# A change to a kernel

A Trainium2 kernel in Tile for eight cores. Each change is traced through the code before it is run; then its result is given, and at the end why.

## The inputs

From the reference program:

~~~python
D_MODEL = 1024
BATCH = 1
SEQ = 512
DEPTH = 1
CHUNK = 64
LEFT_CHUNKS = 8
BAND = LEFT_CHUNKS + 1
N_HEADS = 16
HEAD_DIM = 64
D_ATTN = N_HEADS * HEAD_DIM
MAX_REL = 128
D_RNN = D_MODEL
N_RG_BLOCKS = 16
RG_BLOCK = D_RNN // N_RG_BLOCKS
CONV_W = 4
RG_C = 8.0
D_FF = ((8 * D_MODEL // 3 + 255) // 256) * 256
IN_COLS = 3 * D_ATTN + 2 * D_RNN + 2 * D_MODEL
EPS = 1e-6
NEG_INF = -1e30
kernel_name = "hybrid_chunked_attn_rglru_gated_block"
_drawn_inputs = setup_float32
def setup_float32(seed: int = 0) -> dict:
    key = jax.random.key(0)
    ks = jax.random.split(key, 20)
    L = DEPTH
    def nrm(k, shape, fan_in):
        return jax.random.normal(k, shape, jnp.float32) * (fan_in ** -0.5)
    x = jax.random.normal(ks[0], (BATCH, SEQ, D_MODEL), jnp.float32)
    norm_mix_g = 1.0 + 0.05 * jax.random.normal(ks[1], (L, D_MODEL), jnp.float32)
    w_in = nrm(ks[2], (L, D_MODEL, IN_COLS), D_MODEL)
    b_merge = 0.01 * jax.random.normal(ks[3], (L, 2 * D_MODEL), jnp.float32)
    rel_table = 0.5 * jax.random.normal(ks[4], (L, N_HEADS, 2 * MAX_REL + 1), jnp.float32)
    w_attn_out = nrm(ks[5], (L, D_ATTN, D_MODEL), D_ATTN)
    conv_w = nrm(ks[6], (L, CONV_W, D_RNN), CONV_W)
    conv_b = 0.01 * jax.random.normal(ks[7], (L, D_RNN), jnp.float32)
    w_rg_r = nrm(ks[8], (L, N_RG_BLOCKS, RG_BLOCK, RG_BLOCK), RG_BLOCK)
    b_rg_r = 0.01 * jax.random.normal(ks[9], (L, D_RNN), jnp.float32)
    w_rg_i = nrm(ks[10], (L, N_RG_BLOCKS, RG_BLOCK, RG_BLOCK), RG_BLOCK)
    b_rg_i = 0.01 * jax.random.normal(ks[11], (L, D_RNN), jnp.float32)
    u = jax.random.uniform(ks[12], (L, D_RNN), jnp.float32, 0.9, 0.999)
    a0 = u ** (1.0 / RG_C)
    rg_lambda = jnp.log(a0) - jnp.log1p(-a0)
    w_rnn_out = nrm(ks[13], (L, D_RNN, D_MODEL), D_RNN)
    w_o = nrm(ks[14], (L, D_MODEL, D_MODEL), D_MODEL)
    norm_ffn_g = 1.0 + 0.05 * jax.random.normal(ks[15], (L, D_MODEL), jnp.float32)
    w_ffn_in = nrm(ks[16], (L, D_MODEL, 2 * D_FF), D_MODEL)
    w_ffn_out = nrm(ks[17], (L, D_FF, D_MODEL), D_FF)
    final_norm_g = 1.0 + 0.05 * jax.random.normal(ks[18], (D_MODEL,), jnp.float32)
    return {"x": x, "norm_mix_g": norm_mix_g, "w_in": w_in, "b_merge": b_merge,
            "rel_table": rel_table, "w_attn_out": w_attn_out, "conv_w": conv_w,
            "conv_b": conv_b, "w_rg_r": w_rg_r, "b_rg_r": b_rg_r, "w_rg_i": w_rg_i,
            "b_rg_i": b_rg_i, "rg_lambda": rg_lambda, "w_rnn_out": w_rnn_out, "w_o": w_o,
            "norm_ffn_g": norm_ffn_g, "w_ffn_in": w_ffn_in, "w_ffn_out": w_ffn_out,
            "final_norm_g": final_norm_g}
def setup_float32(seed=0):
    import zlib
    import numpy as np
    out = dict(_drawn_inputs(seed))
    spreads = {}
    factors = {'norm_mix_g': 2.9,
     'b_merge': 25.827,
     'conv_b': 3.199,
     'b_rg_r': 38.212,
     'b_rg_i': 34.542,
     'norm_ffn_g': 4.39}
    for name, (base, spread) in spreads.items():
        noise = np.random.default_rng([zlib.crc32(name.encode()), seed]).standard_normal(out[name].shape)
        drawn = base * np.exp(spread * noise) if base else spread * noise
        out[name] = __import__('jax').numpy.asarray(drawn.astype(out[name].dtype))
    for name, factor in factors.items():
        out[name] = (out[name] * factor).astype(out[name].dtype)
    return out
def setup_inputs():
    return {k: jnp.asarray(v).astype(jnp.bfloat16) for k, v in setup_float32(0).items()}
~~~

## The kernel

This version passes the check below. Lines that stand in the diff are not repeated here, as marked.

~~~python
from concourse import mybir, bass
from concourse.masks import make_identity
AX = ("core_a", "core_b", "hbm")
def input_shard_spec():
    return {
        "rel_table": (None, AX, None),
        "w_attn_out": (None, None, AX),
# ... lines 8 to 14 stand in the diff
        "b_rg_i": (None, AX),
        "rg_lambda": (None, AX),
        "w_rg_r": (None, AX, None, None),
        "w_rg_i": (None, AX, None, None),
    }
def kernel(tc, ins, outs):
    nc = tc.nc
    bf = mybir.dt.bfloat16
    f32 = mybir.dt.float32
    ACT = mybir.ActivationFunctionType
    ALU = mybir.AluOpType
    AXX = mybir.AxisListType.X
    G = [list(range(8))]
    H = 2
    EPS = 1e-6
    out = outs[0][0]
    ds = bass.ds
    import contextlib
    es = contextlib.ExitStack()
    with es:
        sb = es.enter_context(tc.sbuf_pool(name="sb", bufs=1))
        wk = es.enter_context(tc.sbuf_pool(name="wk", bufs=2))
        dr = es.enter_context(tc.tile_pool(name="dr", bufs=1, space=bass.MemoryType.DRAM))
        ps = es.enter_context(tc.psum_pool(name="ps", bufs=1))
        def pmm(name, shape=None, dt=f32, tag="A", bufs=4):
            return ps.tile(shape or [128, 512], dt, name=name, tag=tag, bufs=bufs)
        def T(name, shape, dt=bf):
            return sb.tile(shape, dt, name=name)
        x_sb = T("x_sb", [128, 4, 1024])
        xown = T("xown", [128, 4, 128])
        w_seg = [T(f"w_seg{g}", [128, 8, 128]) for g in range(7)]
        w_ao = T("w_ao", [128, 8, 128])
        w_ro = T("w_ro", [128, 8, 128])
# ... lines 48 to 192 stand in the diff
                nc.tensor.matmul(p[:], w_seg[g][:, k, :], xnT[:, k, 256 * h:256 * h + 256], start=(k == 0), stop=(k == 7))
            return p
# ... lines 195 to 254 stand in the diff
                nk = 128 * (t + 1)
                po = pmm("po", [128, 128])
                for hd in range(2):
                    r = slice(64 * hd, 64 * hd + 64)
                    sc = pmm("sc", [128, 512], tag="S", bufs=2)
                    nc.tensor.matmul(sc[:, 0:nk], qT[r, 128 * t:128 * t + 128], kT[r, 0:nk], start=True, stop=True)
                    sn = wk.tile([128, 512], f32, name="sn")
                    nm = wk.tile([128, 1], f32, name="nm", bufs=4)
                    nc.vector.tensor_tensor_reduce(sn[:, 0:nk], sc[:, 0:nk], biasT[:, hd, 512 - nk:512], 1.0, 3.0e38, ALU.add, ALU.min, nm[:])
                    pe = wk.tile([128, 512], bf, name="pe", bufs=3)
                    rs = wk.tile([128, 1], f32, name="rs", bufs=4)
                    nc.scalar.activation(pe[:, 0:nk], sn[:, 0:nk], ACT.Exp, bias=nm[:], scale=-1.0, accum_out=rs[:])
                    nc.vector.reciprocal(rs[:], rs[:])
                    dg = wk.tile([128, 128], bf, name="dg", bufs=3)
                    nc.vector.tensor_scalar(dg[:], ident[:], rs[:], None, ALU.mult)
                    pT = pmm("pT", [128, 512])
                    for j in range(t + 1):
                        nc.tensor.matmul(pT[:, 128 * j:128 * j + 128], pe[:, 128 * j:128 * j + 128], dg[:], start=True, stop=True)
                    pb = wk.tile([128, 512], bf, name="pb", bufs=3)
                    if hd == 0:
                        nc.vector.tensor_copy(pb[:, 0:nk], pT[:, 0:nk])
                    else:
                        nc.scalar.activation(pb[:, 0:nk], pT[:, 0:nk], ACT.Identity)
# ... lines 278 to 286 stand in the diff
            inc = cc.remote_dma_broadcast_einops(dst, src, remote_sem=s, repeat=pat)
            cc.wait_inc(s, inc, acquire=[dst])
        def a2a(dst, src, pat):
            s = next(sem)
            inc = cc.remote_dma_broadcast_einops(dst, src, remote_sem=s, rearrange=pat)
            cc.wait_inc(s, inc, acquire=[dst])
# ... lines 293 to 372 stand in the diff
            nc.tensor.matmul(pst[:], selq[:].rearrange("p a b -> p (a b)"), ss[:], start=True, stop=True)
            mt = wk.tile([128, 1], f32, name="mt")
            nc.vector.tensor_scalar(mt[:], pst[:], 1.0 / 1024, EPS, ALU.mult, ALU.add)
            rt = wk.tile([128, 1], f32, name="rt")
            nc.gpsimd.tensor_tensor(rt[:], mt[:], mhalf[:, 0:1], ALU.pow)
# ... lines 378 to 420 stand in the diff
~~~

## The check

Each version is built for the chip and then run in the instruction-level simulator with its race detector on. The run must end, and the outputs must be finite and agree with the reference within bounds. A version can fail by a data race, a semaphore race, a deadlock, NaN or inf, wrong values, a read of memory that it has not written, or a refusal by the build. The simulator fills memory that was never written with NaN and refuses most reads of bytes that still belong to an earlier tile. Tile gives a tile its slot at its first write; tiles of one tag take their slots in the order in which the code first writes them, while other ready work may be reordered; a deadlock over slots is found when the kernel is built.

## Change 1, to the kernel above

~~~diff
--- before.py
+++ after.py
@@ -8,7 +8,7 @@
         "w_rnn_out": (None, None, AX),
         "w_o": (None, None, AX),
         "w_ffn_out": (None, AX, None),
-        "b_merge": (None, None),
+        "norm_ffn_g": (None, AX),
         "conv_w": (None, None, AX),
         "conv_b": (None, AX),
         "b_rg_r": (None, AX),
@@ -48,145 +48,204 @@
         w_oo = T("w_oo", [128, 8, 128])
         w_fi = T("w_fi", [128, 8, 2, 352])
         w_fo = T("w_fo", [128, 3, 1024])
-        vecs = T("vecs", [26, 128])
+        veca = T("veca", [9, 128])
+        vecb = T("vecb", [10, 128])
         padt = T("padt", [2, 640])
         hank = T("hank", [128, 2, 512])
         biasT = T("biasT", [128, 2, 512], f32)
         rgw = T("rgw", [128, 2, 128])
         fg = T("fg", [128, 256])
-        orall = [T(f"orall{h}", [128, 8, 2, 256]) for h in range(H)]
+        oall = [T(f"oall{h}", [128, 8, 256]) for h in range(H)]
+        rall = [T(f"rall{h}", [128, 8, 256]) for h in range(H)]
+        hres = [T(f"hres{h}", [128, 8, 32]) for h in range(H)]
         mall = [T(f"mall{h}", [128, 8, 256]) for h in range(H)]
         hall = [T(f"hall{h}", [128, 8, 256]) for h in range(H)]
         ssall = [T(f"ssall{h}", [128, 8, 2], f32) for h in range(H)]
-        prec = [T(f"prec{h}", [128, 2, 1024]) for h in range(H)]
+        prec = [T(f"prec{h}_{t}", [128, 1024]) for h in range(H) for t in range(2)]
         fin = [T(f"fin{h}", [128, 8, 256]) for h in range(H)]
-        pid = nc.sync.partition_id()
-        pid_v = nc.vector.partition_id()
         x2d = ins["x"][0]
         win = ins["w_in"][0].rearrange("(k p) n -> p k n", p=128)
-        for t in range(4):
+        def ld_x(t):
             nc.sync.dma_start(out=x_sb[:, t, :], in_=x2d[t * 128:(t + 1) * 128, :])
-        nc.scalar.dma_start(out=vecs[0:8, :], in_=ins["norm_mix_g"][0].rearrange("(k p) -> k p", p=128))
+        ld_x(0)
+        ld_x(1)
+        nc.scalar.dma_start(out=veca[0:8, :], in_=ins["norm_mix_g"][0].rearrange("(k p) -> k p", p=128))
+        nc.scalar.dma_start(out=veca[8:9, :], in_=ins["rg_lambda"][:, :])
         nc.scalar.dma_start(out=padt[:, 0:257], in_=ins["rel_table"][0])
-        nc.scalar.dma_start(out=vecs[8:16, :], in_=ins["norm_ffn_g"][0].rearrange("(k p) -> k p", p=128))
-        nc.scalar.dma_start(out=vecs[16:20, :], in_=ins["conv_w"][0])
-        nc.scalar.dma_start(out=vecs[20:21, :], in_=ins["conv_b"][:, :])
-        nc.scalar.dma_start(out=vecs[21:22, :], in_=ins["b_rg_r"][:, :])
-        nc.scalar.dma_start(out=vecs[22:23, :], in_=ins["b_rg_i"][:, :])
-        nc.scalar.dma_start(out=vecs[23:24, :], in_=ins["rg_lambda"][:, :])
-        for g in (0, 1, 2, 3):
+        pid = nc.sync.partition_id()
+        def ld_w(g):
             nc.sync.dma_start(out=w_seg[g][:], in_=win[:, :, ds(pid * 128 + g * 1024, 128)])
+        ld_w(0)
+        ld_w(1)
+        ld_x(2)
+        ld_x(3)
+        ld_w(2)
+        nc.sync.dma_start(out=vecb[0:4, :], in_=ins["conv_w"][0])
+        ld_w(3)
+        nc.sync.dma_start(out=vecb[4:5, :], in_=ins["conv_b"][:, :])
+        nc.sync.dma_start(out=vecb[5:6, :], in_=ins["b_rg_r"][:, :])
+        ld_w(4)
+        nc.sync.dma_start(out=vecb[6:7, :], in_=ins["b_rg_i"][:, :])
         bm = ins["b_merge"].rearrange("o (s c) -> (o s) c", s=2)
-        nc.sync.dma_start(out=vecs[24:26, :], in_=bm[:, ds(pid * 128, 128)])
-        for g in (4, 5, 6):
-            nc.sync.dma_start(out=w_seg[g][:], in_=win[:, :, ds(pid * 128 + g * 1024, 128)])
+        nc.sync.dma_start(out=vecb[7:9, :], in_=bm[:, ds(pid * 128, 128)])
+        nc.sync.dma_start(out=vecb[9:10, :], in_=ins["norm_ffn_g"][:, :])
         nc.gpsimd.memset(rgw[:], 0.0)
         for i, nm in enumerate(("w_rg_r", "w_rg_i")):
             for b in range(2):
                 nc.sync.dma_start(out=rgw[64 * b:64 * b + 64, i, 64 * b:64 * b + 64], in_=ins[nm][0, b])
-        nc.sync.dma_start(out=w_ao[:], in_=ins["w_attn_out"][0].rearrange("(k p) n -> p k n", p=128))
-        nc.sync.dma_start(out=w_ro[:], in_=ins["w_rnn_out"][0].rearrange("(k p) n -> p k n", p=128))
-        nc.sync.dma_start(out=w_oo[:], in_=ins["w_o"][0].rearrange("(k p) n -> p k n", p=128))
-        nc.sync.dma_start(out=xown[:], in_=x2d.rearrange("(t p) n -> p t n", p=128)[:, :, ds(pid * 128, 128)])
-        wfi = ins["w_ffn_in"][0].rearrange("(k p) n -> p k n", p=128)
-        for g in range(2):
-            nc.sync.dma_start(out=w_fi[:, :, g, :], in_=wfi[:, :, ds(pid * 352 + g * 2816, 352)])
-        wfo = ins["w_ffn_out"][0]
-        nc.sync.dma_start(out=w_fo[:, 0:2, :], in_=wfo[0:256, :].rearrange("(k p) n -> p k n", p=128))
-        nc.sync.dma_start(out=w_fo[0:96, 2, :], in_=wfo[256:352, :])
-        fgd = ins["final_norm_g"].rearrange("(q f) -> q f", q=4)
-        for q in range(4):
-            nc.sync.dma_start(out=fg[32 * q:32 * q + 32, :], in_=fgd[q:q + 1, :].broadcast_to([32, 256]))
+        ld_w(5)
+        ld_w(6)
+        def ld_tail():
+            nc.sync.dma_start(out=w_ao[:], in_=ins["w_attn_out"][0].rearrange("(k p) n -> p k n", p=128))
+            nc.sync.dma_start(out=w_ro[:], in_=ins["w_rnn_out"][0].rearrange("(k p) n -> p k n", p=128))
+            nc.sync.dma_start(out=w_oo[:], in_=ins["w_o"][0].rearrange("(k p) n -> p k n", p=128))
+            nc.sync.dma_start(out=xown[:], in_=x2d.rearrange("(t p) n -> p t n", p=128)[:, :, ds(pid * 128, 128)])
+            wfi = ins["w_ffn_in"][0].rearrange("(k p) n -> p k n", p=128)
+            for g in range(2):
+                nc.sync.dma_start(out=w_fi[:, :, g, :], in_=wfi[:, :, ds(pid * 352 + g * 2816, 352)])
+            wfo = ins["w_ffn_out"][0]
+            nc.sync.dma_start(out=w_fo[:, 0:2, :], in_=wfo[0:256, :].rearrange("(k p) n -> p k n", p=128))
+            nc.sync.dma_start(out=w_fo[0:96, 2, :], in_=wfo[256:352, :])
+            fgd = ins["final_norm_g"].rearrange("(q f) -> q f", q=4)
+            for q in range(4):
+                nc.sync.dma_start(out=fg[32 * q:32 * q + 32, :], in_=fgd[q:q + 1, :].broadcast_to([32, 256]))
         ident = T("ident", [128, 128])
         make_identity(nc, ident[:])
         onesb = T("onesb", [128, 128])
         nc.gpsimd.memset(onesb[:], 1.0)
         mhalf = T("mhalf", [128, 2], f32)
         nc.gpsimd.memset(mhalf[:], -0.5)
-        sel16 = T("sel16", [128, 16], f32)
-        nc.vector.tensor_reduce(sel16[:], ident[:].rearrange("x (r p) -> x p r", p=16), op=ALU.add, axis=AXX)
-        selt = T("selt", [128, 2, 32])
-        nc.gpsimd.memset(selt[:], 0.0)
-        for t in range(2):
-            nc.vector.tensor_copy(selt[:, t, 16 * t:16 * t + 16], sel16[:])
-        sel32 = T("sel32", [128, 32], f32)
-        nc.vector.tensor_reduce(sel32[:], ident[:].rearrange("x (r p) -> x p r", p=32), op=ALU.add, axis=AXX)
-        selq = T("selq", [128, 4, 32], f32)
-        for q in range(4):
-            nc.vector.tensor_copy(selq[:, q, :], sel32[:])
-        pv_ = pmm("pvec", [128, 1024], bf, tag="T", bufs=2)
-        nc.tensor.transpose(pv_[:, 0:26], vecs[:, :], ident[0:26, 0:26])
-        cols = T("cols", [128, 26], f32)
-        nc.vector.tensor_copy(cols[:], pv_[:, 0:26])
-        gmix = cols[:, 0:8]
-        gffn = cols[:, 8:16]
-        cw = cols[:, 16:20]
-        cb = cols[:, 20:21]
-        hcols = T("hcols", [128, 26], f32)
-        nc.vector.tensor_scalar(hcols[:], cols[:], 0.5, None, ALU.mult)
-        hbr, hbi = hcols[:, 21:22], hcols[:, 22:23]
-        hba, hbb = hcols[:, 24:25], hcols[:, 25:26]
-        lam = cols[:, 23:24]
+        warm = T("warm", [128, 1], f32)
+        nc.scalar.activation(warm[:], mhalf[:, 0:1], ACT.Square)
+        cola = T("cola", [128, 9], f32)
+        colb = T("colb", [128, 10], f32)
+        hcol = T("hcol", [128, 10], f32)
+        gmix = cola[:, 0:8]
+        lam = cola[:, 8:9]
+        cw = colb[:, 0:4]
+        cb = colb[:, 4:5]
+        hbr, hbi = hcol[:, 5:6], hcol[:, 6:7]
+        hba, hbb = hcol[:, 7:8], hcol[:, 8:9]
+        gffn = colb[:, 9:10]
+        cwd = T("cwd", [128, 4, 128])
         sp = T("sp", [128, 8], f32)
-        c_ = lambda i: sp[:, i:i + 1]
-        nc.vector.tensor_scalar(c_(0), lam, -1.0, None, ALU.mult)
-        nc.vector.tensor_tensor(c_(1), c_(0), lam, ALU.min)
-        nc.scalar.activation(c_(2), c_(1), ACT.Exp)
-        nc.vector.tensor_scalar(c_(3), c_(2), 1.0, None, ALU.add)
-        nc.scalar.activation(c_(4), c_(3), ACT.Ln)
-        nc.vector.tensor_scalar(c_(3), c_(3), -1.0, None, ALU.add)
-        nc.vector.tensor_scalar(c_(5), c_(3), 0.0, None, ALU.is_equal)
-        nc.vector.tensor_tensor(c_(4), c_(4), c_(5), ALU.add)
-        nc.vector.tensor_tensor(c_(3), c_(3), c_(5), ALU.add)
-        nc.vector.reciprocal(c_(3), c_(3))
-        nc.vector.tensor_tensor(c_(4), c_(4), c_(2), ALU.mult)
-        nc.vector.tensor_tensor(c_(4), c_(4), c_(3), ALU.mult)
-        nc.vector.tensor_scalar(c_(0), c_(0), 0.0, None, ALU.max)
-        nc.vector.tensor_tensor(c_(4), c_(4), c_(0), ALU.add)
         p4 = T("p4", [128, 1], f32)
         m4 = T("m4", [128, 1], f32)
-        nc.vector.tensor_scalar(p4[:], c_(4), 4.0, None, ALU.mult)
-        nc.vector.tensor_scalar(m4[:], c_(4), -4.0, None, ALU.mult)
-        nc.vector.tensor_copy(padt[:, 257:640], padt[:, 256:257].broadcast_to([2, 383]))
-        pad_d = dr.tile([2, 640], bf, name="pad_d")
-        nc.scalar.dma_start(out=pad_d[:, :], in_=padt[:])
-        hsrc = bass.AP(pad_d.tensor if hasattr(pad_d, "tensor") else pad_d, 1, [[1, 128], [640, 2], [1, 512]])
-        nc.scalar.dma_start(out=hank[:], in_=hsrc)
-        for hd in range(2):
-            nc.vector.tensor_scalar(biasT[:, hd, :], hank[:, hd, ::-1], -1.0, None, ALU.mult)
-            nc.vector.memset(biasT[0:64, hd, 448:512], 1.0e30)
+        def cols_a():
+            pv_ = pmm("pveca", [128, 1024], bf, tag="T", bufs=2)
+            nc.tensor.transpose(pv_[:, 0:9], veca[:, :], ident[0:9, 0:9])
+            nc.vector.tensor_copy(cola[:], pv_[:, 0:9])
+        def cols_b():
+            pv_ = pmm("pvecb", [128, 1024], bf, tag="T", bufs=2)
+            nc.tensor.transpose(pv_[:, 0:10], vecb[:, :], ident[0:10, 0:10])
+            nc.vector.tensor_copy(colb[:], pv_[:, 0:10])
+            nc.vector.tensor_scalar(hcol[:], colb[:], 0.5, None, ALU.mult)
+            for j in range(4):
+                nc.gpsimd.tensor_scalar(cwd[:, j, :], ident[:], cw[:, j:j + 1], None, ALU.mult)
+        def softplus():
+            c_ = lambda i: sp[:, i:i + 1]
+            nc.vector.tensor_scalar(c_(0), lam, -1.0, None, ALU.mult)
+            nc.vector.tensor_tensor(c_(1), c_(0), lam, ALU.min)
+            nc.scalar.activation(c_(2), c_(1), ACT.Exp)
+            nc.vector.tensor_scalar(c_(3), c_(2), 1.0, None, ALU.add)
+            nc.scalar.activation(c_(4), c_(3), ACT.Ln)
+            nc.vector.tensor_scalar(c_(3), c_(3), -1.0, None, ALU.add)
+            nc.vector.tensor_scalar(c_(5), c_(3), 0.0, None, ALU.is_equal)
+            nc.vector.tensor_tensor(c_(4), c_(4), c_(5), ALU.add)
+            nc.vector.tensor_tensor(c_(3), c_(3), c_(5), ALU.add)
+            nc.vector.reciprocal(c_(3), c_(3))
+            nc.vector.tensor_tensor(c_(4), c_(4), c_(2), ALU.mult)
+            nc.vector.tensor_tensor(c_(4), c_(4), c_(3), ALU.mult)
+            nc.vector.tensor_scalar(c_(0), c_(0), 0.0, None, ALU.max)
+            nc.vector.tensor_tensor(c_(4), c_(4), c_(0), ALU.add)
+            nc.vector.tensor_scalar(p4[:], c_(4), 4.0, None, ALU.mult)
+            nc.vector.tensor_scalar(m4[:], c_(4), -4.0, None, ALU.mult)
+        def bias_tile():
+            nc.vector.tensor_copy(padt[:, 257:640], padt[:, 256:257].broadcast_to([2, 383]))
+            pad_d = dr.tile([2, 640], bf, name="pad_d")
+            nc.sync.dma_start(out=pad_d[:, :], in_=padt[:])
+            hsrc = bass.AP(pad_d.tensor if hasattr(pad_d, "tensor") else pad_d, 1, [[1, 128], [640, 2], [1, 512]])
+            nc.sync.dma_start(out=hank[:], in_=hsrc)
+            for hd in range(2):
+                nc.vector.tensor_scalar(biasT[:, hd, :], hank[:, hd, ::-1], -1.0, None, ALU.mult)
+                nc.vector.memset(biasT[0:64, hd, 448:512], 1.0e30)
+        selt = T("selt", [128, 2, 32])
+        selq = T("selq", [128, 4, 32], f32)
+        def sel_consts():
+            sel16 = T("sel16", [128, 16], f32)
+            nc.vector.tensor_reduce(sel16[:], ident[:].rearrange("x (r p) -> x p r", p=16), op=ALU.add, axis=AXX)
+            nc.gpsimd.memset(selt[:], 0.0)
+            for t in range(2):
+                nc.vector.tensor_copy(selt[:, t, 16 * t:16 * t + 16], sel16[:])
+            sel32 = T("sel32", [128, 32], f32)
+            nc.vector.tensor_reduce(sel32[:], ident[:].rearrange("x (r p) -> x p r", p=32), op=ALU.add, axis=AXX)
+            for q in range(4):
+                nc.vector.tensor_copy(selq[:, q, :], sel32[:])
         xnT = T("xnT", [128, 8, 512])
         qT = T("qT", [128, 512])
         kT = T("kT", [128, 512])
         v_sb = T("v_sb", [128, 4, 128])
-        xr = T("xr", [128, 3 + 512], f32)
+        xr = T("xr", [128, 3 + 512])
         nc.vector.memset(xr[:, 0:3], 0.0)
         hseq = T("hseq", [128, 512], f32)
         ga = T("ga", [128, 512], f32)
         gb = T("gb", [128, 512], f32)
-        or_s = [T(f"or_s{h}", [128, 2, 256]) for h in range(H)]
+        o_s = [T(f"o_s{h}", [128, 256]) for h in range(H)]
+        r_s = [T(f"r_s{h}", [128, 256]) for h in range(H)]
+        hg_s = [T(f"hg_s{h}", [128, 256]) for h in range(H)]
+        rb0 = T("rb0", [128, 256], f32)
+        ident2 = T("ident2", [128, 128])
+        nc.gpsimd.tensor_scalar(ident2[:], ident[:], 2.0, None, ALU.mult)
         m_s = [T(f"m_s{h}", [128, 256]) for h in range(H)]
         h_s = [T(f"h_s{h}", [128, 256]) for h in range(H)]
         ss_s = [T(f"ss_s{h}", [128, 2], f32) for h in range(H)]
-        part = [T(f"part{h}", [128, 2, 1024]) for h in range(H)]
+        part = [T(f"part{h}_{t}", [128, 1024]) for h in range(H) for t in range(2)]
         y_s = [T(f"y_s{h}", [128, 256]) for h in range(H)]
-        w_fis = w_fi
         xss = T("xss", [128, 4], f32)
         xrs = T("xrs", [128, 4], f32)
+        def rstd_cols(dst, ss):
+            nc.vector.tensor_scalar(dst, ss, 1.0 / 1024, EPS, ALU.mult, ALU.add)
+            nc.gpsimd.tensor_tensor(dst, dst, mhalf[:], ALU.pow)
+        def rstd_bcast(dst, col):
+            prb = pmm("prb", [128, 2, 128])
+            for t in range(2):
+                dhi = wk.tile([128, 128], bf, name="dhi")
+                nc.vector.tensor_scalar(dhi[:], ident[:], col[:, t:t + 1], None, ALU.mult)
+                dlo = wk.tile([128, 128], bf, name="dlo")
+                nc.vector.scalar_tensor_tensor(dlo[:], ident[:], col[:, t:t + 1], dhi[:], ALU.mult, ALU.subtract)
+                nc.tensor.matmul(prb[:, t, :], onesb[:], dhi[:], start=True, stop=False)
+                nc.tensor.matmul(prb[:, t, :], onesb[:], dlo[:], start=False, stop=True)
+            nc.scalar.activation(dst.rearrange("p (t s) -> p t s", t=2), prb[:], ACT.Identity)
+        def x_sums(h):
+            for t in (2 * h, 2 * h + 1):
+                if t % 2 == 0:
+                    junk = wk.tile([128, 1024], bf, name="junk", bufs=1)
+                    nc.scalar.activation(junk[:], x_sb[:, t, :], ACT.Square, accum_out=xss[:, t:t + 1])
+                else:
+                    junk2 = wk.tile([128, 1024], bf, name="junk2", bufs=1)
+                    nc.vector.tensor_tensor_reduce(junk2[:], x_sb[:, t, :], x_sb[:, t, :], 1.0, 0.0, ALU.mult, ALU.add, xss[:, t:t + 1])
+            c = slice(2 * h, 2 * h + 2)
+            rstd_cols(xrs[:, c], xss[:, c])
+        def x_transpose(t, src):
+            pt = pmm("pt", [128, 8, 128], bf, tag="T", bufs=2)
+            for k in range(8):
+                nc.tensor.transpose(pt[:, k, :], src[:, 128 * k:128 * k + 128], ident[:])
+            o = slice(128 * t, 128 * t + 128)
+            nc.vector.tensor_tensor(xnT[:, 0:4, o], pt[:, 0:4, :], gmix[:, 0:4].unsqueeze(2).broadcast_to([128, 4, 128]), ALU.mult)
+            for k in range(4, 8):
+                nc.scalar.activation(xnT[:, k, o], pt[:, k, :], ACT.Identity, scale=gmix[:, k:k + 1])
         def stage_x(h):
-            for t in (2 * h, 2 * h + 1):
-                junk = wk.tile([128, 1024], bf, name="junk")
-                nc.scalar.activation(junk[:], x_sb[:, t, :], ACT.Square, accum_out=xss[:, t:t + 1])
-            c = slice(2 * h, 2 * h + 2)
-            nc.vector.tensor_scalar(xrs[:, c], xss[:, c], 1.0 / 1024, EPS, ALU.mult, ALU.add)
-            nc.gpsimd.tensor_tensor(xrs[:, c], xrs[:, c], mhalf[:], ALU.pow)
-            for t in (2 * h, 2 * h + 1):
-                xn = wk.tile([128, 1024], bf, name="xn")
-                nc.vector.tensor_scalar(xn[:], x_sb[:, t, :], xrs[:, t:t + 1], None, ALU.mult)
-                pt = pmm("pt", [128, 8, 128], bf, tag="T", bufs=2)
-                for k in range(8):
-                    nc.tensor.transpose(pt[:, k, :], xn[:, 128 * k:128 * k + 128], ident[:])
-                nc.vector.tensor_tensor(xnT[:, :, 128 * t:128 * t + 128], pt[:], gmix.unsqueeze(2).broadcast_to([128, 8, 128]), ALU.mult)
+            if h == 0:
+                for t in range(2):
+                    x_transpose(t, x_sb[:, t, :])
+                x_sums(0)
+                rstd_bcast(rb0[:], xrs[:, 0:2])
+            else:
+                x_sums(1)
+                for t in (2, 3):
+                    xn = wk.tile([128, 1024], bf, name="xn")
+                    nc.vector.tensor_scalar(xn[:], x_sb[:, t, :], xrs[:, t:t + 1], None, ALU.mult)
+                    x_transpose(t, xn[:])
         def proj(g, h, name):
             p = pmm(name, [128, 256])
             for k in range(8):
@@ -195,60 +254,96 @@
         def stage_qkv(h):
             c = slice(256 * h, 256 * h + 256)
             pq = proj(0, h, "pq")
-            nc.scalar.activation(qT[:, c], pq[:], ACT.Identity, scale=-0.125)
+            if h == 0:
+                nc.vector.scalar_tensor_tensor(qT[:, c], pq[:], -0.125, rb0[:], ALU.mult, ALU.mult)
+            else:
+                nc.scalar.activation(qT[:, c], pq[:], ACT.Identity, scale=-0.125)
             pk = proj(1, h, "pk")
-            nc.vector.tensor_copy(kT[:, c], pk[:])
+            if h == 0:
+                nc.vector.tensor_tensor(kT[:, c], pk[:], rb0[:], ALU.mult)
+            else:
+                nc.scalar.activation(kT[:, c], pk[:], ACT.Identity)
             pv = pmm("pv", [128, 2, 128])
             for t in range(2):
                 for k in range(8):
                     nc.tensor.matmul(pv[:, t, :], xnT[:, k, 256 * h + 128 * t:256 * h + 128 * t + 128], w_seg[2][:, k, :], start=(k == 0), stop=(k == 7))
-            nc.scalar.activation(v_sb[:, 2 * h:2 * h + 2, :], pv[:], ACT.Identity)
-        def stage_rnn(h):
+            if h == 0:
+                for t in range(2):
+                    nc.scalar.activation(v_sb[:, t, :], pv[:, t, :], ACT.Identity, scale=xrs[:, t:t + 1])
+            else:
+                nc.scalar.activation(v_sb[:, 2:4, :], pv[:], ACT.Identity)
+        def evac_bf(dst, p, h):
+            if h == 0:
+                nc.vector.tensor_tensor(dst, p[:], rb0[:], ALU.mult)
+            else:
+                nc.scalar.activation(dst, p[:], ACT.Identity)
+        av = [None] * H
+        mu = [None] * H
+        g1 = [None] * H
+        th = [None] * H
+        gl = [None] * H
+        def F(name):
+            return wk.tile([128, 256], f32, name=name)
+        def rnn_a(h):
             s0 = 256 * h
             pxr = proj(3, h, "pxr")
-            nc.scalar.activation(xr[:, 3 + s0:3 + s0 + 256], pxr[:], ACT.Identity)
-            xc = wk.tile([128, 256], f32, name="xc")
-            nc.vector.tensor_scalar(xc[:], xr[:, s0:s0 + 256], cw[:, 0:1], cb, ALU.mult, ALU.add)
-            for j in range(1, 4):
-                nc.vector.scalar_tensor_tensor(xc[:], xr[:, s0 + j:s0 + j + 256], cw[:, j:j + 1], xc[:], ALU.mult, ALU.add)
+            evac_bf(xr[:, 3 + s0:3 + s0 + 256], pxr, h)
+            pxc = pmm("pxc", [128, 256])
+            for j in range(4):
+                nc.tensor.matmul(pxc[:], cwd[:, j, :], xr[:, s0 + j:s0 + j + 256], start=(j == 0), stop=(j == 3))
             xcb = wk.tile([128, 256], bf, name="xcb")
-            nc.gpsimd.tensor_copy(xcb[:], xc[:])
+            nc.scalar.activation(xcb[:], pxc[:], ACT.Identity, bias=cb)
+            xc = F("xc")
+            nc.vector.tensor_scalar(xc[:], pxc[:], cb, None, ALU.add)
             pri = pmm("pri", [128, 2, 256])
             for i in range(2):
                 nc.tensor.matmul(pri[:, i, :], rgw[:, i, :], xcb[:], start=True, stop=True)
-            tr = wk.tile([128, 256], f32, name="tr")
+            tr = F("tr")
             nc.scalar.activation(tr[:], pri[:, 0, :], ACT.Tanh, bias=hbr, scale=0.5)
-            ti = wk.tile([128, 256], f32, name="ti")
+            av[h] = F("av")
+            nc.scalar.activation(av[h][:], tr[:], ACT.Exp, bias=m4[:], scale=m4[:])
+            tau = F("tau")
+            nc.scalar.activation(tau[:], tr[:], ACT.Tanh, bias=p4[:], scale=p4[:])
+            a2 = F("a2")
+            nc.scalar.activation(a2[:], av[h][:], ACT.Square)
+            ti = F("ti")
             nc.scalar.activation(ti[:], pri[:, 1, :], ACT.Tanh, bias=hbi, scale=0.5)
-            av = wk.tile([128, 256], f32, name="av")
-            nc.scalar.activation(av[:], tr[:], ACT.Exp, bias=m4[:], scale=m4[:])
-            tau = wk.tile([128, 256], f32, name="tau")
-            nc.scalar.activation(tau[:], tr[:], ACT.Tanh, bias=p4[:], scale=p4[:])
-            a2 = wk.tile([128, 256], f32, name="a2")
-            nc.gpsimd.tensor_tensor(a2[:], av[:], av[:], ALU.mult)
-            wv = wk.tile([128, 256], f32, name="wv")
+            wv = F("wv")
             nc.vector.scalar_tensor_tensor(wv[:], a2[:], 1.0, tau[:], ALU.add, ALU.mult)
-            mu = wk.tile([128, 256], f32, name="mu")
-            nc.scalar.activation(mu[:], wv[:], ACT.Sqrt)
-            g1 = wk.tile([128, 256], f32, name="g1")
-            nc.vector.scalar_tensor_tensor(g1[:], ti[:], 1.0, xc[:], ALU.add, ALU.mult)
-            bx = wk.tile([128, 256], f32, name="bx")
-            nc.vector.scalar_tensor_tensor(bx[:], g1[:], 0.5, mu[:], ALU.mult, ALU.mult)
-            nc.vector.tensor_tensor_scan(hseq[:, s0:s0 + 256], av[:], bx[:], hseq[:, s0 - 1:s0] if h else 0.0, ALU.mult, ALU.add)
+            g1[h] = F("g1")
+            nc.vector.scalar_tensor_tensor(g1[h][:], ti[:], 1.0, xc[:], ALU.add, ALU.mult)
+            return wv
+        def rnn_g(h):
             pg = proj(4, h, "pg")
-            x2 = wk.tile([128, 256], f32, name="x2")
-            nc.scalar.activation(x2[:], pg[:], ACT.Square)
+            if h == 0:
+                gx = F("gx")
+                nc.vector.tensor_tensor(gx[:], pg[:], rb0[:], ALU.mult)
+            else:
+                gx = pg
+            x2 = F("x2")
+            nc.scalar.activation(x2[:], gx[:], ACT.Square)
             nc.vector.tensor_scalar(x2[:], x2[:], 0.044715, 1.0, ALU.mult, ALU.add)
-            nc.vector.tensor_tensor(x2[:], x2[:], pg[:], ALU.mult)
-            th = wk.tile([128, 256], f32, name="th")
-            nc.scalar.activation(th[:], x2[:], ACT.Tanh, scale=0.7978845608028654)
-            gl = wk.tile([128, 256], f32, name="gl")
-            nc.vector.scalar_tensor_tensor(gl[:], th[:], 1.0, pg[:], ALU.add, ALU.mult)
-            nc.vector.scalar_tensor_tensor(or_s[h][:, 1, :], hseq[:, s0:s0 + 256], 0.5, gl[:], ALU.mult, ALU.mult)
+            nc.vector.tensor_tensor(x2[:], x2[:], gx[:], ALU.mult)
+            th[h] = F("th")
+            nc.scalar.activation(th[h][:], x2[:], ACT.Tanh, scale=0.7978845608028654)
+            gl[h] = F("gl")
+            nc.vector.scalar_tensor_tensor(gl[h][:], th[h][:], 1.0, gx[:], ALU.add, ALU.mult)
+        def rnn_b(h, wv):
+            s0 = 256 * h
+            mu[h] = F("mu")
+            nc.scalar.activation(mu[h][:], wv[:], ACT.Sqrt)
+            bx = F("bx")
+            nc.vector.scalar_tensor_tensor(bx[:], g1[h][:], 0.5, mu[h][:], ALU.mult, ALU.mult)
+            nc.vector.tensor_tensor_scan(hseq[:, s0:s0 + 256], av[h][:], bx[:], hseq[:, s0 - 1:s0] if h else 0.0, ALU.mult, ALU.add)
+            nc.vector.scalar_tensor_tensor(r_s[h][:], hseq[:, s0:s0 + 256], 0.5, gl[h][:], ALU.mult, ALU.mult)
         def stage_gates(h):
             c = slice(256 * h, 256 * h + 256)
             for g, dst, hb in ((5, ga, hba), (6, gb, hbb)):
                 p = proj(g, h, "pgt")
+                if h == 0:
+                    gt = F("gt")
+                    nc.vector.tensor_tensor(gt[:], p[:], rb0[:], ALU.mult)
+                    p = gt
                 nc.scalar.activation(dst[:, c], p[:], ACT.Tanh, bias=hb, scale=0.5)
         def stage_attn(h):
             for t in (2 * h, 2 * h + 1):
@@ -278,9 +373,9 @@
                     for j in range(t + 1):
                         nc.tensor.matmul(po[r, :], v_sb[:, j, r], pb[:, 128 * j:128 * j + 128], start=(j == 0), stop=(j == t))
                 tt = t - 2 * h
-                nc.vector.tensor_copy(or_s[h][:, 0, 128 * tt:128 * tt + 128], po[:])
-        shared = [t[:] for grp in (orall, mall, hall, ssall, prec, fin) for t in grp]
-        cc = es.enter_context(tc.collective(replica_groups=G, shared_outs=shared, sems=6 * H))
+                nc.vector.tensor_copy(o_s[h][:, 128 * tt:128 * tt + 128], po[:])
+        shared = [t[:] for grp in (oall, rall, mall, hall, hres, ssall, prec, fin) for t in grp]
+        cc = es.enter_context(tc.collective(replica_groups=G, shared_outs=shared, sems=9 * H))
         sem = iter(cc.sems)
         def gather(dst, src, pat):
             s = next(sem)
@@ -293,80 +388,72 @@
         def stage_ya(h):
             c = slice(256 * h, 256 * h + 256)
             py = pmm("py", [128, 2, 256])
-            for i, w in ((0, w_ao), (1, w_ro)):
+            for i, w, src in ((0, w_ao, oall), (1, w_ro, rall)):
                 for k in range(8):
-                    nc.tensor.matmul(py[:, i, :], w[:, k, :], orall[h][:, k, i, :], start=(k == 0), stop=(k == 7))
+                    nc.tensor.matmul(py[:, i, :], w[:, k, :], src[h][:, k, :], start=(k == 0), stop=(k == 7))
             m0 = wk.tile([128, 256], f32, name="m0")
             nc.vector.scalar_tensor_tensor(m0[:], ga[:, c], 1.0, py[:, 0, :], ALU.add, ALU.mult)
             m1 = wk.tile([128, 256], f32, name="m1")
             nc.vector.scalar_tensor_tensor(m1[:], gb[:, c], 1.0, py[:, 1, :], ALU.add, ALU.mult)
-            m2 = wk.tile([128, 256], f32, name="m2")
-            nc.vector.tensor_tensor(m2[:], m0[:], m1[:], ALU.add)
-            nc.vector.tensor_scalar(m_s[h][:], m2[:], 0.5, None, ALU.mult)
+            nc.vector.tensor_tensor(m_s[h][:], m0[:], m1[:], ALU.add)
         def stage_h(h):
             ph = pmm("ph", [128, 256])
             for k in range(8):
                 nc.tensor.matmul(ph[:], w_oo[:, k, :], mall[h][:, k, :], start=(k == 0), stop=False)
             for t in range(2):
-                nc.tensor.matmul(ph[:, 128 * t:128 * t + 128], xown[:, 2 * h + t, :], ident[:], start=False, stop=(t == 1))
-            nc.scalar.activation(h_s[h][:], ph[:], ACT.Identity)
+                nc.tensor.matmul(ph[:, 128 * t:128 * t + 128], xown[:, 2 * h + t, :], ident2[:], start=False, stop=(t == 1))
+            hgc = wk.tile([128, 1], f32, name="hgc")
+            nc.vector.tensor_scalar(hgc[:], gffn, 0.5, None, ALU.mult)
+            nc.scalar.activation(hg_s[h][:], ph[:], ACT.Identity, scale=hgc[:])
             sq = wk.tile([128, 256], bf, name="sq")
-            nc.scalar.activation(sq[:], ph[:], ACT.Square)
+            nc.scalar.activation(sq[:], ph[:], ACT.Square, scale=0.5)
             pss = pmm("pss", [128, 2])
             for t in range(2):
                 nc.tensor.matmul(pss[:, t:t + 1], sq[:, 128 * t:128 * t + 128], onesb[:, 0:1], start=True, stop=True)
             nc.vector.tensor_copy(ss_s[h][:], pss[:])
+            nc.vector.tensor_scalar(h_s[h][:], ph[:], 0.5, None, ALU.mult)
         def stage_ffn(h):
             ms = wk.tile([128, 2], f32, name="ms")
             nc.vector.tensor_reduce(ms[:], ssall[h][:].rearrange("p r t -> p t r"), op=ALU.add, axis=AXX)
-            nc.vector.tensor_scalar(ms[:], ms[:], 1.0 / 1024, EPS, ALU.mult, ALU.add)
-            rst = wk.tile([128, 2], f32, name="rst")
-            nc.gpsimd.tensor_tensor(rst[:], ms[:], mhalf[:], ALU.pow)
-            prb = pmm("prb", [128, 2, 128])
-            for t in range(2):
-                dhi = wk.tile([128, 128], bf, name="dhi")
-                nc.vector.tensor_scalar(dhi[:], ident[:], rst[:, t:t + 1], None, ALU.mult)
-                dlo = wk.tile([128, 128], bf, name="dlo")
-                nc.vector.scalar_tensor_tensor(dlo[:], ident[:], rst[:, t:t + 1], dhi[:], ALU.mult, ALU.subtract)
-                nc.tensor.matmul(prb[:, t, :], onesb[:], dhi[:], start=True, stop=False)
-                nc.tensor.matmul(prb[:, t, :], onesb[:], dlo[:], start=False, stop=True)
+            rstd_cols(ms[:], ms[:])
             rb = wk.tile([128, 256], f32, name="rb")
-            nc.scalar.activation(rb[:].rearrange("p (t s) -> p t s", t=2), prb[:], ACT.Identity)
+            rstd_bcast(rb[:], ms[:])
             hid = wk.tile([128, 3, 256], bf, name="hid")
             for i in range(3):
                 M = 96 if i == 2 else 128
                 pgu = pmm("pgu", [128, 2, 256])
                 for g in range(2):
                     for k in range(8):
-                        nc.tensor.matmul(pgu[0:M, g, :], w_fis[:, k, g, 128 * i:128 * i + M], hall[h][:, k, :], start=(k == 0), stop=(k == 7))
+                        nc.tensor.matmul(pgu[0:M, g, :], w_fi[:, k, g, 128 * i:128 * i + M], hall[h][:, k, :], start=(k == 0), stop=(k == 7))
                 t1 = wk.tile([128, 256], f32, name="t1")
                 nc.vector.tensor_tensor(t1[0:M], pgu[0:M, 0, :], rb[0:M], ALU.mult)
                 sg = wk.tile([128, 256], bf, name="sg")
                 nc.scalar.activation(sg[0:M], t1[0:M], ACT.Silu)
                 u1 = wk.tile([128, 256], bf, name="u1")
                 nc.vector.tensor_tensor(u1[0:M], pgu[0:M, 1, :], rb[0:M], ALU.mult)
-                nc.vector.tensor_tensor(hid[0:M, i, :], sg[0:M], u1[0:M], ALU.mult)
-            for t in range(2):
-                for n in range(2):
-                    pf = pmm("pf", [128, 512])
-                    for i in range(3):
-                        M = 96 if i == 2 else 128
-                        nc.tensor.matmul(pf[:], hid[0:M, i, 128 * t:128 * t + 128], w_fo[0:M, i, 512 * n:512 * n + 512], start=(i == 0), stop=(i == 2))
-                    if n == 0:
-                        nc.vector.tensor_copy(part[h][:, t, 0:512], pf[:])
-                    else:
-                        nc.scalar.activation(part[h][:, t, 512:1024], pf[:], ACT.Identity)
+                nc.vector.tensor_tensor(hid[0:M, i, :].rearrange("m (t s p) -> m s t p", s=8, t=2), sg[0:M].rearrange("m (s t p) -> m s t p", s=8, t=2), u1[0:M].rearrange("m (s t p) -> m s t p", s=8, t=2), ALU.mult)
+            return hid
+        def ffn_out(h, hid, t):
+            for n in range(2):
+                pf = pmm("pf", [128, 512])
+                for i in range(3):
+                    M = 96 if i == 2 else 128
+                    hv = hid[0:M, i, 128 * t:128 * t + 128]
+                    nc.tensor.matmul(pf[:], hv, w_fo[0:M, i, 512 * n:512 * n + 512], start=(i == 0), stop=(i == 2))
+                if n == 0:
+                    nc.vector.tensor_copy(part[2 * h + t][:, 0:512], pf[:])
+                else:
+                    nc.scalar.activation(part[2 * h + t][:, 512:1024], pf[:], ACT.Identity)
+            a2a(prec[2 * h + t][:], part[2 * h + t][:], "R (S p) f -> S (R p) f")
         def stage_final(h):
-            hd_ = wk.tile([128, 8, 2, 16], bf, name="hd_")
-            nc.vector.tensor_copy(hd_[:], hall[h][:].rearrange("p r (t s) -> p r t s", t=2)[:, :, :, ds(pid_v * 16, 16)])
             pfin = pmm("pfin", [128, 256])
             for q in range(4):
                 o = slice(32 * q, 32 * q + 32)
+                for j in range(2):
+                    nc.tensor.matmul(pfin[o, 128 * j:128 * j + 128], hres[h][:, 2 * q + j, :], ident[:], start=(j == 0), stop=False, skip_group_check=True)
                 for t in range(2):
-                    nc.tensor.matmul(pfin[o, :], selt[:, t, :], prec[h][:, t, 256 * q:256 * q + 256], start=(t == 0), stop=False, skip_group_check=True)
-                for j in range(2):
-                    nc.tensor.matmul(pfin[o, 128 * j:128 * j + 128], hd_[:, 2 * q + j, :, :].rearrange("p t s -> p (t s)"), ident[:], start=False, stop=(j == 1), skip_group_check=True)
-            jk = wk.tile([128, 256], f32, name="jk")
+                    nc.tensor.matmul(pfin[o, :], selt[:, t, :], prec[2 * h + t][:, 256 * q:256 * q + 256], start=False, stop=(t == 1), skip_group_check=True)
+            jk = wk.tile([128, 256], f32, name="jk", bufs=1)
             ss = wk.tile([128, 1], f32, name="fss")
             nc.scalar.activation(jk[:], pfin[:], ACT.Square, accum_out=ss[:])
             pst = pmm("pst", [128, 1])
@@ -378,43 +465,57 @@
             nc.vector.scalar_tensor_tensor(y_s[h][:], pfin[:], rt[:], fg[:], ALU.mult, ALU.mult)
         def store(h):
             for q in range(4):
-                for t in range(2):
-                    b = 32 * q + 16 * t
-                    r0 = 256 * h + 128 * t
-                    nc.sync.dma_start(
-                        out=out[r0:r0 + 128, 256 * q:256 * q + 256].rearrange("(r p) f -> p r f", p=16),
-                        in_=fin[h][b:b + 16, :, :])
+                eng = nc.sync if q % 2 == 0 else nc.scalar
+                eng.dma_start(
+                    out=out[256 * h:256 * h + 256, 256 * q:256 * q + 256].rearrange("(r p) f -> p r f", p=32),
+                    in_=fin[h][32 * q:32 * q + 32, :, :])
+        def e_gather(dst, src, h):
+            gather(dst[h][:], src[h][:], "R p f -> S p R f")
+        cols_a()
         stage_x(0)
         stage_qkv(0)
+        softplus()
+        bias_tile()
+        cols_b()
+        wv0 = rnn_a(0)
+        stage_attn(0)
+        e_gather(oall, o_s, 0)
         stage_x(1)
-        stage_rnn(0)
-        stage_attn(0)
-        gather(orall[0][:], or_s[0][:], "R p a f -> S p R a f")
+        rnn_g(0)
+        rnn_b(0, wv0)
+        e_gather(rall, r_s, 0)
+        ld_tail()
+        sel_consts()
+        stage_qkv(1)
+        wv1 = rnn_a(1)
+        stage_attn(1)
+        e_gather(oall, o_s, 1)
         stage_gates(0)
-        stage_qkv(1)
-        for k in range(8):
-            nc.vector.tensor_scalar(w_fis[:, k, :, :], w_fi[:, k, :, :], gffn[:, k:k + 1], None, ALU.mult)
-        stage_rnn(1)
+        rnn_g(1)
+        rnn_b(1, wv1)
+        e_gather(rall, r_s, 1)
         stage_ya(0)
-        gather(mall[0][:], m_s[0][:], "R p f -> S p R f")
-        stage_attn(1)
-        gather(orall[1][:], or_s[1][:], "R p a f -> S p R a f")
+        e_gather(mall, m_s, 0)
         stage_gates(1)
         stage_h(0)
-        gather(hall[0][:], h_s[0][:], "R p f -> S p R f")
+        e_gather(hall, hg_s, 0)
         gather(ssall[0][:], ss_s[0][:], "R p f -> S p R f")
+        a2a(hres[0][:], h_s[0][:], "R p (S s) -> S p R s")
         stage_ya(1)
-        gather(mall[1][:], m_s[1][:], "R p f -> S p R f")
-        stage_ffn(0)
-        a2a(prec[0][:], part[0][:], "R (S p) t f -> S (R p) t f")
+        e_gather(mall, m_s, 1)
         stage_h(1)
-        gather(hall[1][:], h_s[1][:], "R p f -> S p R f")
+        e_gather(hall, hg_s, 1)
         gather(ssall[1][:], ss_s[1][:], "R p f -> S p R f")
+        a2a(hres[1][:], h_s[1][:], "R p (S s) -> S p R s")
+        hid0 = stage_ffn(0)
+        ffn_out(0, hid0, 0)
+        ffn_out(0, hid0, 1)
         stage_final(0)
-        gather(fin[0][:], y_s[0][:], "R p f -> S p R f")
+        e_gather(fin, y_s, 0)
         store(0)
-        stage_ffn(1)
-        a2a(prec[1][:], part[1][:], "R (S p) t f -> S (R p) t f")
+        hid1 = stage_ffn(1)
+        ffn_out(1, hid1, 0)
+        ffn_out(1, hid1, 1)
         stage_final(1)
-        gather(fin[1][:], y_s[1][:], "R p f -> S p R f")
+        e_gather(fin, y_s, 1)
         store(1)
~~~

### Trace

1. The hunks in order.
 - Shard spec: `"b_merge": (None, None)` goes, `"norm_ffn_g": (None, AX)` comes.
 - Setup: `vecs` splits into `veca` [9,128] and `vecb` [10,128]; `orall` into `oall`/`rall`; `hres` is new; `prec` and `part` become four tiles each; constants move into functions; `xr` becomes bf16; `cwd`, `rb0`, `ident2`, `warm` are new.
 - x stage: the first half is transposed unnormalised, with `rb0` applied later.
 - Recurrence: split into `rnn_a`, `rnn_g`, `rnn_b`; the convolution runs on TensorE.
 - Attention: writes `o_s`; semaphores become `9 * H`.
 - Merge and FFN: factor 0.5 moves, gain moves into `hg_s`, `hid` columns are permuted, two a2a per half.
 - Final: `hres` replaces `hd_`, `store` uses 32-row blocks, and the call order changes.

2. Shards. Does `b_merge` lose its full width? `x` and `final_norm_g` have no entry in the spec and are read whole, `w_in` has none and is indexed by `pid` over its full width, and `norm_ffn_g` had none when all 1024 values were loaded. A missing entry therefore means replicated. `bm[:, ds(pid * 128, 128)]` still indexes 1024 columns, and `norm_ffn_g[:, :]` is [1,128] per core.

3. Vectors. `veca` rows 0-7 are gmix and row 8 is lambda. `vecb` rows 0-3 are conv_w, 4 conv_b, 5 b_rg_r, 6 b_rg_i, 7-8 b_merge, 9 norm_ffn_g. Views: `cw = colb[:, 0:4]`, `cb` 4, `hbr, hbi` 5 and 6, `hba, hbb` 7 and 8, `gffn` 9. All rows are written before `cols_a`/`cols_b`. Does the odd width of 9 in the bf16 transpose hurt? The Trainium skill's PSUM page says an odd count zeroes the half-word after the last element; that is `pv_` column 9, and only `pv_[:, 0:9]` is read. Closed.

4. SBUF space, in bytes per partition with 32-byte padding. The `sb` weights, x and `xown` give 47104. `veca`, `vecb`, `padt`, `hank`, `biasT`, `rgw`, `fg` bring 56064. The four gathered buffers bring 88832, and `hres`, `ssall`, `prec`, `fin` 106368. Constants with `cwd` and selectors reach 109088, `xnT` through `gb` 127552, the six sent tile pairs with `rb0`, `ident2`, `ss_s` 135040, and `part`, `xss`, `xrs` 143296. In `wk`: junk, junk2, xn, dhi, dlo 9216; fifteen `F` names at 2048 add 30720; xcb 1024; attention tiles 11264; m0, m1, hgc, sq 5184; ms, rb, hid, t1, sg, u1 9280; jk and three columns 1216; sum 67904. The total is 211200 against 208 KiB = 212992, the skill's approximate usable size. It fits with about 1,600 left.

5. PSUM. Tag A has 4 banks, S 2, T 2: eight. Can a held tile block? In `rnn_a`, `pxr`, `pxc` and `pri` are each read by instructions that need no later tag-A tile. `rnn_g(1)` keeps `pg` as `gx` until `gl`, and no other tag-A tile lies between. In `wk`, `av`, `g1`, `wv`, `gl` and `hid` outlive their function, with at most one per half and two slots. `junk` and `junk2` have one slot but no reader. No cycle.

6. First-half norm. `xnT` holds x times gmix for tokens 0-255. Each consumer at h=0: q and k multiply `rb0`; v has tokens on partitions and uses `scale=xrs[:, t:t + 1]`; `evac_bf`, `gx` and `gt` multiply `rb0`. `rstd_bcast(rb0[:], xrs[:, 0:2])` is traced before `stage_qkv(0)`, and `rb0` is written once, so `stage_gates(0)` after `stage_x(1)` still reads half 0. The second half normalises `xn`. Every consumer is covered.

7. New sums on VectorE. `tensor_tensor_reduce(junk2, x, x, 1.0, 0.0, mult, add, xss)` follows attention's argument order, seed 0.0 for add. The elementwise output is bf16; the accumulator is f32 `xss`. Both inputs start at partition 0.

8. Convolution. `cwd[:, j, :]` is diag(cw_j), built by gpsimd in SBUF. Four matmuls, start at j=0 and stop at j=3, read `xr[:, s0 + j:...]`. For h=0, j=0 columns 0-255 include the zeroed 0-2; for h=1, j=0 columns 256-511 include 256-258 written at h=0. `cb` is added in both `xcb` and `xc`. ACT and DVE share the bank of `pxc`, and Tile orders pairs of engines on a bank.

9. Factor two. `m_s` = m0+m1 is twice the old value, and `ident2` doubles x, so `ph` = 2h. `hgc` is 0.5·gffn, Square uses scale 0.5, `h_s` multiplies 0.5. The gain acts on this core's 128 features, the partition axis of `ph`. Exact match with the old algebra.

10. Token permutation. `hid` column t·128+16s+p takes column 32s+16t+p of `sg` and `u1`. `ffn_out` t puts that token in row 16s+p; a2a sends rows 16S..16S+15 to rank S, landing at row 16R+p. `selt[:, t, 16t+p]` sums R into row 16t+p: token 32S+16t+p. `hres` takes tokens 32S..32S+31. S=0: 0-31; S=3, t=1, p=5: 117; S=7: 224-255. `store` writes row 256h+32r+p from `fin[32q+p, r]`. All agree.

11. `pfin` flags. For each q, j=0 starts on columns 0-127 and j=1 writes 128-255 without start. Does j=1 add to stale data? The Trainium skill says start clears the bits of the whole bank on the written quadrant, so j=1 overwrites. Then both t add over 256 columns. Each q has its own quadrant.

12. Collectives. Per half: oall, rall, mall, hall, ssall, hres, two prec, fin = 9, so 18 in total. Each destination is dedicated and listed in `shared`, each source is written once, and the order is identical on every core. The pattern `"R p (S s) -> S p R s"` gives [128,8,32], the shape of `hres`. How the helper lowers a free-axis split is not printed.

13. Moves. Do the late loads precede their readers? `ld_tail` and `sel_consts` come before `stage_ya(0)`, `stage_h` and `stage_final`. `bias_tile` precedes `stage_attn(0)`; its DRAM write and read still share one queue, sync instead of scalar. The skill states no completion order on either queue; the tile `pad_d` carries the dependency, through the same handle as before. `pid_v` and `w_fis` have no remaining printed use.

14. Forecast. No fault was found. Residual risk lies in tight SBUF, the free-axis a2a and the bf16 output of the new reduce. The riskiest new access is the unstarted j=1 write in `pfin`, closed by `start=(j == 0)` clearing the whole bank quadrant. The version should pass.

Verdict before the run: it passes the check (chance of passing: 77 in 100).

### Result

The version passed the check.

## Why change 1 passed

A near version was refused by the build:

~~~text
AssertionError: matmul: the stationary operand (lhsT) lowers to [[768, 128], [32, 8], [1, 16]], which must be a [K, M] pattern with exactly one free dimension (got 3 dims including the partition dim); slice or rearrange lhsT so its free dims merge (the compiler back end: "RHS AP can only have one free dimension")
~~~

From that version to this one:

~~~diff
--- before.py
+++ after.py
@@ -220,8 +220,8 @@
             for t in (2 * h, 2 * h + 1):
                 if t % 2 == 0:
-                    junk = wk.tile([128, 1024], bf, name="junk")
+                    junk = wk.tile([128, 1024], bf, name="junk", bufs=1)
                     nc.scalar.activation(junk[:], x_sb[:, t, :], ACT.Square, accum_out=xss[:, t:t + 1])
                 else:
-                    junk2 = wk.tile([128, 1024], bf, name="junk2")
+                    junk2 = wk.tile([128, 1024], bf, name="junk2", bufs=1)
                     nc.vector.tensor_tensor_reduce(junk2[:], x_sb[:, t, :], x_sb[:, t, :], 1.0, 0.0, ALU.mult, ALU.add, xss[:, t:t + 1])
             c = slice(2 * h, 2 * h + 2)
@@ -432,5 +432,5 @@
                 u1 = wk.tile([128, 256], bf, name="u1")
                 nc.vector.tensor_tensor(u1[0:M], pgu[0:M, 1, :], rb[0:M], ALU.mult)
-                nc.vector.tensor_tensor(hid[0:M, i, :], sg[0:M], u1[0:M], ALU.mult)
+                nc.vector.tensor_tensor(hid[0:M, i, :].rearrange("m (t s p) -> m s t p", s=8, t=2), sg[0:M].rearrange("m (s t p) -> m s t p", s=8, t=2), u1[0:M].rearrange("m (s t p) -> m s t p", s=8, t=2), ALU.mult)
             return hid
         def ffn_out(h, hid, t):
@@ -439,5 +439,5 @@
                 for i in range(3):
                     M = 96 if i == 2 else 128
-                    hv = hid[0:M, i, :].rearrange("m (s t p) -> m s t p", s=8, t=2)[:, :, t, :]
+                    hv = hid[0:M, i, 128 * t:128 * t + 128]
                     nc.tensor.matmul(pf[:], hv, w_fo[0:M, i, 512 * n:512 * n + 512], start=(i == 0), stop=(i == 2))
                 if n == 0:
@@ -454,5 +454,5 @@
                 for t in range(2):
                     nc.tensor.matmul(pfin[o, :], selt[:, t, :], prec[2 * h + t][:, 256 * q:256 * q + 256], start=False, stop=(t == 1), skip_group_check=True)
-            jk = wk.tile([128, 256], f32, name="jk")
+            jk = wk.tile([128, 256], f32, name="jk", bufs=1)
             ss = wk.tile([128, 1], f32, name="fss")
             nc.scalar.activation(jk[:], pfin[:], ACT.Square, accum_out=ss[:])
~~~

The place most exposed to a refusal is the stationary operand of `ffn_out`. Each t takes every other block of 16 tokens, 128 columns of `hid` that lie apart in token order.

The near version sliced them at the matmul: `hid[0:M, i, :].rearrange("m (t s p)...` did not exist there, and `hv` was `rearrange("m (s t p) -> m s t p", s=8, t=2)[:, :, t, :]`. Rows of 3 x 256 = 768 elements then give `[[768, 128], [32, 8], [1, 16]]`. A run of 16 followed by a step of 32 cannot merge, so two free dims remain. The message states the rule: lhsT takes exactly one free dimension.

This version moves the permutation into the VectorE write of `hid`, whose output steps are 16, 128 and 1. `hv = hid[0:M, i, 128 * t:128 * t + 128]` is then one contiguous run. Column 128t+16s+p holds token 32s+16t+p, which `selt`, `hres` and `store` assume.

The near version also had two slots each for `junk`, `junk2` and `jk`: 5120 bytes more, 216320 by count against about 212992. A refusal for space is likely but not run, since the matmul message came first.

On a chip. No chip run of this version is shown, and a pass in the simulator leaves that open.

The trace in hindsight. Step 10 carries the token order, the value side of the line that mattered, and step 4's total recounts to 143296 + 67904 = 211200, leaving about 1,600 bytes. No step counted the free dimensions of `hv` as a stationary operand, the rule on which the near version was refused, so the real risk is covered only in part. The single slots of `junk`, `junk2` and `jk` are counted in step 4. Step 12 left the lowering of `"R p (S s) -> S p R s"` open; the pass settles it, with the bf16 reduce and the space margin of step 14, for the build and simulator only.

To carry over. When a token permutation is moved around a matmul, write the stationary operand as steps and counts and check that its free dims merge into one, then follow the permuted order through to the selector and the store.
